# A change to a kernel

A Trainium2 kernel in Tile. Each change is traced through the code before it is run; then its result is given, and at the end why.

## The inputs

From the reference program:

~~~python
D_MODEL = 1024
BATCH = 1
SEQ = 256
DEPTH = 2
N_EVEN = (DEPTH + 1) // 2
N_ODD = DEPTH // 2
N_NORMS = 6
D_FF = ((8 * D_MODEL // 3 + 127) // 128) * 128
FFN_RES = 0.5
SB_HEADS = 8
SB_HEAD_DIM = 64
SB_WIDTH = SB_HEADS * SB_HEAD_DIM
SB_BLOCK = 128
CONV_CH = D_MODEL // 2
CONV_WIDTH = 31
EVEN_IN = 3 * SB_WIDTH + 2 * CONV_CH
EVEN_OUT = SB_WIDTH + CONV_CH
GLA_HEADS = 4
GLA_KEY = D_MODEL // 2
GLA_VAL = D_MODEL
GLA_DK = GLA_KEY // GLA_HEADS
GLA_DV = GLA_VAL // GLA_HEADS
GATE_RANK = 16
GATE_TAU = 16.0
GLA_CHUNK = 64
ODD_IN = 2 * GLA_KEY + 2 * GLA_VAL + GATE_RANK
NORM_EPS = 1e-6
DEPTH_2 = 1
N_HEADS_A = 8
HEAD_DIM_A = 64
ROT_DIM = HEAD_DIM_A // 4
ROPE_THETA = 500000.0
N_HEADS_IDX = 8
HEAD_DIM_IDX = 64
TOPK_MAX = 256
Q_BLOCK = 128
N_HEADS_R = 4
HEAD_DIM_RK = 128
HEAD_DIM_RV = 256
RET_CHUNK = 128
RET_THETA = 10000.0
D_FF_2 = 2816
NEG = -1e30
D_IN = sum(SPLIT_SIZES)
_drawn_inputs = setup_inputs
def setup_inputs(seed=0):
    out = dict(first_inputs(seed))
    for name, value in second_inputs(seed + 1).items():
        if name != "x":
            out[name + "_2"] = value
    return out
def setup_inputs(seed=0):
    import zlib
    import numpy as np
    out = dict(_drawn_inputs(seed))
    spreads = {}
    factors = {'conv_ln_b': 3.476,
     'gla_b_gate': 8.0,
     'b_ada_2': 8.0,
     'norm1_w_2': 8.0,
     'gn_w_2': 8.0,
     'norm2_w_2': 8.0,
     'final_norm_w_2': 2.85}
    for name, (base, spread) in spreads.items():
        noise = np.random.default_rng([zlib.crc32(name.encode()), seed]).standard_normal(out[name].shape)
        drawn = base * np.exp(spread * noise) if base else spread * noise
        out[name] = __import__('jax').numpy.asarray(drawn.astype(out[name].dtype))
    for name, factor in factors.items():
        out[name] = (out[name] * factor).astype(out[name].dtype)
    return out
~~~

## The kernel

This version passes the check below. Parts that the changes do not touch are left out, as marked.

~~~python
from contextlib import ExitStack
import numpy as np
import concourse.bass as bass
import concourse.tile as tile
from concourse import mybir
from concourse._compat import with_exitstack
F32 = mybir.dt.float32
F32R = mybir.dt.float32r
U8 = mybir.dt.uint8
AF = mybir.ActivationFunctionType
ALU = mybir.AluOpType
AX = mybir.AxisListType.X
S = 256
D = 1024
FF = 2816
NJ = FF // 256
EPS = 1e-6
NEG = -1e30
CW = 31
WCH = 1024
NRAW = 4
NS4 = 28
NS2 = 16
NH = 3
TB = (5, 6)
KO = (0, 4, 1, 5, 2, 6, 3, 7)
TD, TP, TC = (3, 2), 3, ((5, 6), (4, 6), (3, 6), (4, 6))
PRE = (1, 1, 2)
PRT = ((0, 0, 0), (1, 0, 0))
PRF = (0, 0, 2)
CT, CS = (2, 2), (0, 1)
CU = (0, 1, 2)
DEPTH = (14, (12, 9), (10, 10), (10, 10))
NT = 2
LO, CL = ((1, 0), (1, 1)), 1
SV = 3
NA = 3
LC = (1, 2, 1, 2, 2, 2, 2, 2)
NW = 8
KS = (1, 3, 5, 7)
TE = (2, 0, 4, 4)
HL = ((1, 1),)
W2 = dict(qa=0, ka=512, va=1024, iq=1536, ik=2048, iw=2112, qr=2120, kr=2632,
          vr=3144, gr=4168, ga=5192, gb=6216)
def constants():
# ... lines 46 to 81 left out
    c["c_rot"] = np.stack([np.tile(cos, (2, 1)), np.tile(sin, (2, 1))], 1)
    lg = np.log(np.float32(1.0) - np.float32(2.0) ** (-5.0 - np.arange(4, dtype=np.float32))).astype(np.float32)
# ... lines 84 to 92 left out
def weight_plan(a):
    plan = []
    def cols(name, w, c0, n, k0=0, nk=8):
        plan.append((name, w[k0 * 128:(k0 + nk) * 128, c0:c0 + n].rearrange("(k p) c -> p k c", p=128), nk, n))
    def tall(name, w, c0):
        for k0 in (0, 4):
            cols(name, w, c0, 256, k0, 4)
    def wide(name, w, c0=0, n=1024, nk=8):
        for cc in range(c0, c0 + n, 512):
            for k0 in range(0, nk, 2):
                cols(name, w, cc, 512, k0, 2)
    def tail(name, w):
        for k0 in range(0, 8, 2):
            for cc in (0, 512):
                cols(name, w, cc, 512, k0, 2)
    def ffn(wa, wb, b0, wo):
        for j in range(NJ + 1):
            if j == 0:
                for k0 in (0, 4):
                    cols("fa", wa, 0, 256, k0, 4)
                    cols("fb", wb, b0, 256, k0, 4)
            elif j < NJ:
                tall("fa", wa, j * 256)
                tall("fb", wb, b0 + j * 256)
            for i in range(2 if 0 < j <= NJ - NH else 2 * NH if j == NJ else 0):
                cols("fo", wo, 0, 1024, 2 * (min(j - 1, NJ - NH)) + i, 1)
# ... lines 119 to 163 left out
    def __init__(self, xh, xl):
        self.h, self.l = xh, xl
        self.r = None
        self.rb = None
@with_exitstack
def block_kernel(ctx: ExitStack, tc: tile.TileContext, a: dict, out: bass.AP, upto: int = 99):
    nc = tc.nc
    pe, act, dve, pool = nc.tensor, nc.scalar, nc.vector, nc.gpsimd
    const = ctx.enter_context(tc.tile_pool(name="const", bufs=1))
    raws = ctx.enter_context(tc.tile_pool(name="raws", bufs=NRAW))
    sm = ctx.enter_context(tc.tile_pool(name="sm", bufs=4))
    wk = ctx.enter_context(tc.tile_pool(name="wk", bufs=1))
    ps = ctx.enter_context(tc.tile_pool(name="ps", bufs=8, space=bass.MemoryType.PSUM))
    ctx.enter_context(tc.manual_schedule())
    def pb():
        return ps.tile([128, 512], F32, tag="pb", name="pb")
    def pp():
        return [pb(), pb()]
    def x8(shape, dt=F32R, name="x8"):
        return wk.tile(shape, dt, tag="x8", name=name, bufs=4)
    def s4(shape, dt=F32, name="s4"):
        return wk.tile(shape, dt, tag="s4", name=name, bufs=NS4)
    def s2(shape, dt=F32, name="s2"):
        return wk.tile(shape, dt, tag="s2", name=name, bufs=NS2)
# ... lines 188 to 191 left out
    def feed_dma(n):
        while pos["dma"] < min(n, len(plan)):
            i = pos["dma"]
            _, src, nk, n_ = plan[i]
            r = raws.tile([128, WCH], F32, tag="raw", name="raw")
            nc.sync.dma_start(r[:, :nk * n_].rearrange("p (k c) -> p k c", k=nk), src)
            raw_t[i] = r
            pos["dma"] += 1
    def feed_cv(n, lo_on=dve):
        while pos["cv"] < min(n, len(plan)):
# ... lines 202 to 218 left out
            pos["cv"] += 1
    def nxt(*names, ahead=True):
        i = pos["use"]
        for d_, nm in enumerate(names):
            assert plan[i + d_][0] == nm, (plan[i + d_][0], nm)
        n = i + len(names)
        feed_cv(max(n, min(i - 1 + pos["depth"], pos["cv"] + len(names) + 1)) if ahead else n)
        pos["use"] += len(names)
        for _ in names:
            for f in list(side):
                f()
        r = [cv_t.pop(i + d_) for d_ in range(len(names))]
        return r if len(r) > 1 else r[0]
    def catch_up(n, lo_on=dve):
        feed_cv(min(pos["use"] - 1 + pos["depth"], pos["cv"] + n), lo_on)
    def mm3(o, lh, ll, rh, rl, start, stop):
        pe.matmul(o, lh, rh, start=start, stop=False)
        pe.matmul(o, lh, rl, start=False, stop=False)
        pe.matmul(o, ll, rh, start=False, stop=stop)
    def tsl(t):
        return slice(t * 128, (t + 1) * 128)
    rows = const.tile([128, 3, 128], F32, name="rows")
    cols_ = const.tile([128, 3, 128], F32, name="cols")
    ident = const.tile([128, 128], F32, name="ident")
    ones = const.tile([128, 128], F32, name="ones")
    h = const.tile([128, 2, D], F32, name="h")
# ... lines 245 to 254 left out
    eps = const.tile([128, 1], F32, name="eps")
    dve.memset(eps, EPS)
    mhalf = const.tile([128, 4], F32, name="mhalf")
    dve.memset(mhalf, -0.5)
    def row_load(b, r0, src):
        pool.dma_start(rows[r0:r0 + src.shape[0], b, :], src)
    def col_load(b, n):
        p0 = pb()
        pe.transpose(p0[:, :n], rows[:n, b, :], ident[:n, :n])
        dve.tensor_copy(cols_[:, b, :n], p0[:, :n])
    def late_rows():
        row_load(2, 0, a["norm1_w_2"].rearrange("(k p) -> k p", p=128))
        row_load(2, 8, a["norm2_w_2"].rearrange("(k p) -> k p", p=128))
        row_load(2, 16, a["c_2"].rearrange("o (k p) -> (o k) p", p=128))
        row_load(2, 24, a["conv_dw_b"].rearrange("o (k p) -> (o k) p", p=128))
        row_load(2, 28, a["conv_ln_g"].rearrange("o (k p) -> (o k) p", p=128))
        row_load(2, 32, a["conv_ln_b"].rearrange("o (k p) -> (o k) p", p=128))
        row_load(2, 36, a["b_ada_2"].rearrange("(k p) -> k p", p=128))
        row_load(1, 0, a["conv_dw_w"][0].rearrange("w (k p) -> (w k) p", p=128))
    def gcol(l, n):
        c0 = (l * 6 + n) * 8
        return cols_[:, 0, c0:c0 + 8]
    def brow(src):
        t = s4([128, D], name="brow")
        pool.dma_start(t, bass.AP(tensor=src.tensor, offset=src.offset, ap=[[0, 128], [1, D]]))
        return t
    def rsqrt1(eng, ss, m, neps):
        v = sm.tile([128, 1], F32, tag="rs_v", name="rs_v")
        y = sm.tile([128, 1], F32, tag="rs_y", name="rs_y")
        eng.tensor_scalar(v, ss[:, 0:1], ss[:, 1:2], neps, op0=ALU.add, op1=ALU.add)
        eng.tensor_scalar(v, v, 4.0 ** -m, None, op0=ALU.mult)
        pool.tensor_tensor(y, v, mhalf[:, :1], op=ALU.pow)
        return y
    def rsqrtn(v, n):
        y = sm.tile([128, n], F32, tag="rn_y", name="rn_y")
        pool.tensor_tensor(y, v, mhalf[:, :n], op=ALU.pow)
        return y
    def sumsq1(ss, i, src, scale=1.0):
        sq = s2([128, 512], name="sq")
        act.activation(sq, src, AF.Square, scale=scale, accum_out=ss[:, i:i + 1])
    def sumsq(src2):
        ss = sm.tile([128, 2], F32, tag="ss", name="ss")
        for i in range(2):
            sumsq1(ss, i, src2[i])
        return ss
    def add_normed(t, f, gb, m, rin=None):
        tm = [s2([128, 512], name="tm") for _ in range(2)]
        def gain(i):
            g_ = gb[:, i * 512:(i + 1) * 512]
            if rin is None:
                dve.tensor_tensor(tm[i], f[i], g_, op=ALU.mult)
            else:
                dve.scalar_tensor_tensor(tm[i], in0=f[i], scalar=rin, in1=g_, op0=ALU.mult, op1=ALU.mult)
        def add(i):
            hv = h[:, t, i * 512:(i + 1) * 512]
            dve.scalar_tensor_tensor(hv, in0=tm[i], scalar=r, in1=hv, op0=ALU.mult, op1=ALU.add)
        ss = sm.tile([128, 2], F32, tag="ss", name="ss")
# ... lines 312 to 320 left out
    def add_gated(t, f, g):
        for i in range(2):
            hv = h[:, t, i * 512:(i + 1) * 512]
            tm = s2([128, 512], name="tm")
            dve.tensor_tensor(tm, f[i], g[:, i * 512:(i + 1) * 512], op=ALU.mult)
            dve.tensor_tensor(hv, hv, tm, op=ALU.add)
            if i == 0:
                yield
    def h_trans(nz, t, halves):
        if 0 in halves:
            nz.p = pp()
        for i in halves:
            for k in range(4):
                c0 = i * 512 + k * 128
                pe.transpose(nz.p[i][:, k * 128:(k + 1) * 128], h[:, t, c0:c0 + 128], ident)
    class Lazy:
        early = False
        def __init__(self, g):
            self.g = g
            self.x = Norm(x8([128, 8, S], name="xh"), x8([128, 8, S], name="xl"))
            self.x.r = [None, None]
        def trans(self, t, halves=(0, 1)):
            h_trans(self, t, halves)
        def spread(self, t=0):
            pass
        def evac(self, t):
            for k in KO:
                self.evac1(t, k)
        def evac1(self, t, k):
                x, sl = self.x, tsl(t)
                pk = self.p[k // 4][:, (k % 4) * 128:(k % 4 + 1) * 128]
                gk = self.g[:, k:k + 1]
                act.activation(x.h[:, k, sl], pk, AF.Copy, scale=gk)
                dve.scalar_tensor_tensor(x.l[:, k, sl], in0=pk, scalar=gk, in1=x.h[:, k, sl],
                                         op0=ALU.mult, op1=ALU.subtract)
        def scale(self, t):
            ss = sumsq([h[:, t, :512], h[:, t, 512:]])
            self.x.r[t] = rsqrt1(pool, ss, 5, D * EPS)
        def rows(self):
            p = pb()
            for t in range(2):
                pe.transpose(p[:, tsl(t)], self.x.r[t].to_broadcast([128, 128]), ident)
            self.x.rb = s2([128, S], name="rb")
            dve.tensor_copy(self.x.rb, p[:, :S])
    class Shifted:
        early = True
        def __init__(self, g, shift, fill):
            self.g, self.sh, self.fill = g, shift, fill
            self.x = Norm(x8([128, 8, S], name="xh"), x8([128, 8, S], name="xl"))
        def trans(self, t, halves=(0, 1)):
            h_trans(self, t, halves)
            if 1 not in halves:
                return
            self.r = rsqrt1(dve, sumsq([h[:, t, :512], h[:, t, 512:]]), 5, D * EPS)
            self.pg = [s2([128, 4, 128], name="pg") for _ in range(2)]
            for k in range(8):
                act.activation(self.pg[k // 4][:, k % 4], self.p[k // 4][:, (k % 4) * 128:(k % 4 + 1) * 128], AF.Copy,
                               scale=self.g[:, k:k + 1])
        def spread(self, t=0):
            if t:
                self.late = self.fill[1]()
            self.q = pb()
            pe.transpose(self.q[:, :128], self.r.to_broadcast([128, 128]), ident)
        def evac(self, t):
            x, sl = self.x, tsl(t)
            rb = self.q[:, None, :128]
            def scaled(k0, k1):
                v = self.pg[k0 // 4][:, k0 % 4:k0 % 4 + k1 - k0]
                dve.tensor_tensor(v, v, rb.to_broadcast([128, k1 - k0, 128]), op=ALU.mult)
# ... lines 390 to 399 left out
            (self.late if t else self.fill[0]())()
        def scale(self, t):
            pass
        def rows(self):
            pass
# ... lines 405 to 410 left out
        for _ in fin(0):
# ... lines 412 to 426 left out
        for _ in f1:
# ... lines 428 to 430 left out
    def rows_T(t, src, xh, xl, halves=(0, 1)):
        sl = tsl(t)
        p = {i: pb() for i in halves}
        for i in halves:
            for k in range(4):
                pe.transpose(p[i][:, k * 128:(k + 1) * 128], src[:, (4 * i + k) * 128:(4 * i + k + 1) * 128], ident)
        for i in halves:
            pk = p[i].rearrange("p (k c) -> p k c", k=4)
            act.activation(xh[:, 4 * i:4 * i + 4, sl], pk, AF.Copy)
            dve.tensor_tensor(xl[:, 4 * i:4 * i + 4, sl], pk, xh[:, 4 * i:4 * i + 4, sl], op=ALU.subtract)
    def split_sb(hi, lo, full):
        act.activation(hi, full, AF.Copy)
        dve.tensor_tensor(lo, full, hi, op=ALU.subtract)
    def wproj2(o, chs, x):
        for i in range(2):
            cs = slice(i * 128, (i + 1) * 128)
            for half in range(2):
                for k in range(4):
                    kk = 4 * half + k
                    mm3(o[:, i * S:(i + 1) * S], chs[half][0][:, k, cs], chs[half][1][:, k, cs],
                        x.h[:, kk], x.l[:, kk], kk == 0, kk == 7)
    def wp(name, x):
        p = pb()
        wproj2(p, nxt(name, name), x)
        return p
    def two(z):
        return z.rearrange("p (c s) -> p c s", c=2)
    def bc2(z):
        return z[:, None, :].to_broadcast([128, 2, S])
    def smm(o, t, ch, k0, nk, xh, xl):
        for k in range(ch[0].shape[1]):
            kk = k0 + k
            mm3(o, xh[:, kk, tsl(t)], xl[:, kk, tsl(t)], ch[0][:, k], ch[1][:, k], kk == 0, kk == nk - 1)
    def sproj(o, name, xh, xl, nk=8):
        for k0 in range(0, nk, 2):
            ch = nxt(name)
            for t in range(2):
                smm(o(t), t, ch, k0, nk, xh, xl)
    def sproj_ab(o, name, xh, xl, nk=8, mid=None):
        chs = nxt(*[name] * (nk // 2), ahead=mid is None)
        for t in range(2):
            for i, ch in enumerate(chs):
                if t == 0 and i == nk // 2 - 1 and mid:
                    mid.trans(1, [0])
                smm(o(t), t, ch, 2 * i, nk, xh, xl)
            if t == 0 and mid:
                mid.trans(1, [1])
                mid.evac(1)
                mid.scale(1)
                catch_up(CU[2])
# ... lines 481 to 485 left out
        def bank(t, n):
            f[t][n] = f[t][n] or pb()
            return f[t][n]
        def one(t, n, i):
            smm(bank(t, n), t, chs[i][n], 2 * i, 8, xh, xl)
# ... lines 491 to 509 left out
        def pieces():
            i0 = len(chs)
            cs = nxt(*[name] * (2 * (4 - i0)), ahead=False)
            for i in range(i0, 4):
                chs[i] = cs[2 * (i - i0):2 * (i - i0) + 2]
            return lambda t: [(lambda n=n, i=i: one(t, n, i)) for n in range(2) for i in todo[t][n]]
        return f, part, pieces
    mod = const.tile([128, 48], F32, name="mod")
    part = const.tile([128, 192], F32, name="part")
    sc = const.tile([128, 8], F32, name="sc")
    ada = {"i": 0, "acc": None}
    w_ada = a["w_ada_2"]
    NAD = 96
# ... lines 523 to 544 left out
    def ada_sum():
        if "fold" in ada:
            p = pb()
            pe.matmul(p[:, :192], ada.pop("fold"), part, start=True, stop=True)
            pv = p[:, :192].rearrange("p (c g) -> p c g", g=4)
            for g in range(4):
                ps_ = slice(32 * g, 32 * g + 32)
                dve.tensor_tensor(mod[ps_], pv[ps_, :, g], cols_[ps_, 2, 36:84], op=ALU.add)
    def gate_row(c0):
        g = s4([128, D], name="gate")
        def products(n):
            p = pb()
            for k in range(4):
                c = c0 + 4 * n + k
                pe.transpose(p[:, k * 128:(k + 1) * 128], mod[:, c:c + 1].to_broadcast([128, 128]), ident)
            return lambda: act.activation(g[:, n * 512:(n + 1) * 512], p, AF.Copy)
        return g, [lambda: products(0), lambda: products(1)]
# ... lines 562 to 564 left out
        def split_h(u):
            hh, hl = s2([128, 2, S], F32R, name="hh"), s2([128, 2, S], F32R, name="hl")
            split_sb(hh, hl, u)
            return hh, hl
# ... lines 569 to 598 left out
        def fpart(j, i, ch, t, n):
            hh, hl = hp[j]
            cs = slice(n * 512, (n + 1) * 512)
            mm3(f[t][n], hh[:, i, tsl(t)], hl[:, i, tsl(t)], ch[0][:, 0, cs], ch[1][:, 0, cs],
                j == 0 and i == 0, j == NJ - 1 and i == 1)
# ... lines 604 to 639 left out
        def pieces(t):
            def part(j, n):
                for i in range(2):
                    fpart(j, i, cho[2 * (j - NJ + NH) + i], t, n)
            return [(lambda j=j, n=n: part(j, n)) for n in range(2) for j in range(NJ - NH, NJ)]
        return f, pieces
    def even_mixer(nz):
# ... lines 647 to 703 left out
        def conv_some(n=None, m=TP):
            if n is None:
                n = TD[len(calls) % len(TD)]
                calls.append(n)
            for q, n_ in ((dq, n), (aq, m)):
                for _ in range(min(n_, len(q))):
                    tap(*q.pop(0))
# ... lines 711 to 731 left out
        qT, kT = s4([128, 4, S], name="qT"), s4([128, 4, S], name="kT")
        st = {}
        def qk(c, mid=()):
            p = wp("hq", x)
            for f in mid:
                f()
            dve.scalar_tensor_tensor(qT[:, 2 * c:2 * c + 2], in0=two(p), scalar=0.125, in1=bc2(x.rb),
                                     op0=ALU.mult, op1=ALU.mult)
            p = wp("hk", x)
            dve.tensor_tensor(kT[:, 2 * c:2 * c + 2], two(p), bc2(x.rb), op=ALU.mult)
        def logits(hp, pz, last):
            for i in range(2):
                pe.matmul(pz[i][:, :384], idr, zmask, start=True, stop=False)
            for c0, c1, s_ in ((0, 256, 0), (256, 384, 128)):
                for i in range(2):
                    o = 64 * i
                    pe.matmul(pz[i][:, c0:c1], kT[o:o + 64, hp, s_:s_ + 128], qT[o:o + 64, hp, s_:],
                              start=False, stop=last and c0 > 0)
        def z_(hp):
            pz = pp()
            logits(hp, pz, True)
            st[hp] = pz
        def e_(hp):
            pz = st[hp]
            e = s4([128, 2, 384], name="ze")
            for i in range(2):
                act.activation(e[:, i], pz[i][:, :384], AF.Abs)
            act.activation(e, e, AF.Exp, scale=-1.0)
            act.activation(e, e, AF.Ln, bias=1.0)
            conv_some(TE[hp], 0)
            for i in range(2):
                dve.scalar_tensor_tensor(e[:, i], in0=pz[i][:, :384], scalar=0.0, in1=e[:, i],
                                         op0=ALU.max, op1=ALU.add)
            st[hp] = pz, e
        def c_(hp):
            pz, e = st[hp]
            w = s4([128, 2, 384], name="zw")
            logits(hp, pz, False)
            for i in range(2):
                pe.matmul(pz[i][:, 0:256], ntri, e[:, i, 0:256], start=False, stop=False)
                pe.matmul(pz[i][:, 128:256], nones, e[:, i, 256:384], start=False, stop=False)
                pe.matmul(pz[i][:, 256:384], ntri, e[:, i, 256:384], start=False, stop=True)
            for i in range(2):
                act.activation(w[:, i], pz[i][:, :384], AF.Exp)
            st[hp] = w
        def o_(hp):
            w = st.pop(hp)
            po = pb()
            for i in range(2):
                o = 64 * i
                hs = slice((2 * hp + i) * 64, (2 * hp + i + 1) * 64)
                pe.matmul(po[o:o + 64, 0:256], v[:, 0, hs], w[:, i, :256], start=True, stop=False)
                pe.matmul(po[o:o + 64, 128:256], v[:, 1, hs], w[:, i, 256:], start=False, stop=True)
            act.activation(mh[:, hp], po[:, :S], AF.Copy)
            dve.tensor_tensor(ml[:, hp], po[:, :S], mh[:, hp], op=ALU.subtract)
        pm, pq = [], []
        def conv_mean():
            pm.append(pb())
            for c in range(4):
                pe.matmul(pm[0][:, :S], mean1, y[:, c], start=c == 0, stop=c == 3)
            for c in range(4):
                dve.tensor_tensor(y[:, c], y[:, c], pm[0][:, :S], op=ALU.subtract)
                act.activation(y2[:, c], y[:, c], AF.Square)
        def conv_var():
# ... lines 796 to 804 left out
            dve.scalar_tensor_tensor(t, in0=t, scalar=0.5, in1=rs, op0=ALU.mult, op1=ALU.mult)
            dve.scalar_tensor_tensor(rs, in0=t, scalar=1.5, in1=rs, op0=ALU.subtract, op1=ALU.mult, reverse0=True)
            for c in range(4):
                dve.tensor_tensor(y[:, c], y[:, c], rs, op=ALU.mult)
            for c in range(4):
                act.activation(y2[:, c], y[:, c], AF.Silu, scale=cols_[:, 2, 28 + c:29 + c],
                               bias=cols_[:, 2, 32 + c:33 + c])
                split_sb(mh[:, 4 + c], ml[:, 4 + c], y2[:, c])
        def z01():
            for hp in range(2):
                z_(hp)
                e_(hp)
# ... lines 817 to 832 left out
        conv_some(99, 99)
        part(HL, True)
        y2 = s4([128, 4, S], name="y2")
        c_(2)
# ... lines 837 to 843 left out
    def odd_mixer(nz):
        x = nz.x
        pos["depth"] = DEPTH[2][1]
        sc_ = s4([128, 2, 4, 128], name="scores")
        sx = s2([128, 4, 128], name="cross")
        v = [s4([128, D], name="v") for _ in range(2)]
        def evac_v(pv, n):
            for t in range(2):
                act.activation(v[t][:, n * 512:(n + 1) * 512], pv[t], AF.Copy, scale=x.r[t])
        pv = pp()
        sproj_ab(lambda t: pv[t], "gv", x.h, x.l, mid=nz)
        evac_v(pv, 0)
        sel = s2([128, 8, 128], U8, name="sel")
# ... lines 857 to 868 left out
        pool.memset(sc_, 0.0)
        pl = pb()
        ch = nxt("gl")
        for k in range(8):
            mm3(pl[:16, :S], ch[0][:, k], ch[1][:, k], x.h[:, k], x.l[:, k], k == 0, k == 7)
        act.preload_act_table_set("natural_log_exp_and_others")
        qT, kT = s4([128, 4, S], name="qT"), s4([128, 4, S], name="kT")
        def qk(c):
            p = wp("gq", x)
            if c == 0:
                nz.rows()
                dve.tensor_tensor(glr[:16], pl[:16, :S], x.rb[:16], op=ALU.mult)
            dve.scalar_tensor_tensor(qT[:, 2 * c:2 * c + 2], in0=two(p), scalar=128 ** -0.5, in1=bc2(x.rb),
                                     op0=ALU.mult, op1=ALU.mult)
            p = wp("gk", x)
            dve.tensor_tensor(kT[:, 2 * c:2 * c + 2], two(p), bc2(x.rb), op=ALU.mult)
        qk(0)
        lev = s2([128, 2, 256], F32R, name="lev")
        act.activation(lev, lr, AF.Copy)
        act.activation(sel, sf, AF.Copy)
        del lr, sf
        pu = pp()
        for t in range(2):
            pe.matmul(pu[t], glr[:17, tsl(t)], wg[:17], start=True, stop=True)
        ge = s4([128, 2, 512], name="ge")
        for t in range(2):
            act.activation(ge[:, t], pu[t], AF.Abs)
        act.activation(ge, ge, AF.Exp, scale=-1.0)
        act.activation(ge, ge, AF.Ln, bias=1.0)
        for t in range(2):
# ... lines 899 to 902 left out
        def keep_level(l, p):
            for t in range(2):
                dve.copy_predicated(sc_[:, t], sel[:, l:l + 1].to_broadcast([128, 4, 128]),
                                    p[t].rearrange("p (h c) -> p h c", h=4))
        cs, last = s4([128, 4, S], name="cs"), s4([128, 4, S], name="last")
        exs = {}
        def gate_sums():
            for t in range(2):
                p = pp()
                for hd in range(4):
                    o = p[hd // 2][:, (hd % 2) * 256:(hd % 2 + 1) * 256]
                    hs = slice(hd * 128, (hd + 1) * 128)
                    pe.matmul(o, gh[:, t, hs], lev[:, t], start=True, stop=False)
                    pe.matmul(o, gl[:, t, hs], lev[:, t], start=False, stop=True)
                for i in range(2):
                    pv = p[i].rearrange("p (h l c) -> p h l c", h=2, l=2)
                    act.activation(cs[:, 2 * i:2 * i + 2, tsl(t)], pv[:, :, 0], AF.Copy)
                    act.activation(last[:, 2 * i:2 * i + 2, tsl(t)], pv[:, :, 1], AF.Exp)
        def halves(z, n):
            z = z.rearrange("p h s -> p (h s)").rearrange("p (b u i) -> p b u i", u=2, i=n)
            return z[:, :, 0], z[:, :, 1]
        def with_qk(e, n, eng):
            (e0, e1), k0, q1 = halves(e, n), halves(kT, n)[0], halves(qT, n)[1]
            eng.tensor_tensor(e0, e0, k0, op=ALU.mult)
            eng.tensor_tensor(e1, e1, q1, op=ALU.mult)
        def decay(l):
# ... lines 929 to 931 left out
            ex = exs[l // 2][:, l % 2]
            (e0, e1), (c0, c1) = halves(ex, n), halves(cs, n)
            mid = c0[:, :, n - 1:n].to_broadcast([128, 512 // n, n])
            pool.tensor_tensor(e0, mid, c0, op=ALU.subtract)
            if l:
                pool.tensor_tensor(e1, c1, mid, op=ALU.subtract)
# ... lines 938 to 942 left out
        def level(l):
            p = pp()
            if l == 8:
                e = last
                for hd in range(4):
                    pe.matmul(p[0][:, hd * 128:(hd + 1) * 128], e[:, hd, :128], e[:, hd, 128:], start=True, stop=True)
                act.activation(sx.rearrange("p h c -> p (h c)"), p[0], AF.Copy)
                return
            e = exs[(l - 1) // 2][:, (l - 1) % 2] if l else None
            if l == 1:
                for t in range(2):
                    for hd in range(4):
                        c0 = t * 128
                        pe.matmul(p[0][0:64, (4 * t + hd) * 64:(4 * t + hd + 1) * 64], e[:, hd, c0:c0 + 64],
                                  e[:, hd, c0 + 64:c0 + 128], start=True, stop=True)
                act.activation(sc_[0:64, :, :, 64:128], p[0][0:64].rearrange("p (t h c) -> p t h c", t=2, h=4), AF.Copy)
                return
            for t in range(2):
                for hd in range(4):
                    o = p[t][:, hd * 128:(hd + 1) * 128]
                    if l == 0:
                        pe.matmul(o, kT[:, hd, tsl(t)], qT[:, hd, tsl(t)], start=True, stop=True)
                    else:
                        pe.matmul(o, e[:, hd, tsl(t)], e[:, hd, tsl(t)], start=True, stop=True)
            keep_level(l, p)
        sr = [s4([128, D], name="sr") for _ in range(2)]
        def evac_r(pv, n, *ts):
            for t in ts:
                act.activation(sr[t][:, n * 512:(n + 1) * 512], pv[t], AF.Silu, scale=x.r[t])
        def gain_r(n, *ts):
            for t in ts:
                rv = sr[t][:, n * 512:(n + 1) * 512].rearrange("p (h c) -> p h c", h=2)
                pool.tensor_tensor(rv, rv, gn[:, None, :].to_broadcast([128, 2, 256]), op=ALU.mult)
        gate_sums()
        level(0)
        steps = [lambda: decay(0), lambda: with_qk(last, 128, dve), lambda: decay(1), lambda: decay(2), lambda: level(1),
                 lambda: decay(3), lambda: level(8), lambda: level(2), lambda: level(3), lambda: decay(4),
                 lambda: level(4), lambda: decay(5), lambda: level(5), lambda: decay(6), lambda: level(6)]
        cuts = list(LC)
        def some_steps():
            for _ in range(cuts.pop(0) if cuts else 0):
                steps.pop(0)()
        side.append(some_steps)
        pv = pp()
        sproj(lambda t: pv[t], "gv", x.h, x.l)
        evac_v(pv, 1)
        pv = pp()
        sproj(lambda t: pv[t], "gr", x.h, x.l)
        evac_r(pv, 0, 0, 1)
        side.remove(some_steps)
# ... lines 993 to 995 left out
        oh, ol = x8([128, 8, S], name="oh"), x8([128, 8, S], name="ol")
        po = [pp(), pp()]
        def pov(t, hd):
            return po[t][hd // 2][:, (hd % 2) * 256:(hd % 2 + 1) * 256]
        rn, oy = [], [s4([128, D], name="oy") for _ in range(2)]
        for t in range(2):
            for hd in range(4):
                vs = slice(hd * 256, (hd + 1) * 256)
                if t:
                    pe.matmul(pov(t, hd), sx[:, hd], v[0][:, vs], start=True, stop=False)
                pe.matmul(pov(t, hd), sc_[:, t, hd], v[t][:, vs], start=not t, stop=True)
            ss = sm.tile([128, 4], F32, tag="ss4", name="ss4")
            for hd in range(4):
                sq = s2([128, 512], name="sq")
                act.activation(sq[:, :256], pov(t, hd), AF.Square, accum_out=ss[:, hd:hd + 1])
            v2 = sm.tile([128, 4], F32, tag="v4", name="v4")
            dve.tensor_scalar(v2, ss, 1.0 / 256, EPS, op0=ALU.mult, op1=ALU.add)
            rn.append(rsqrtn(v2, 4))
            if t == 0:
                gain_r(0, 0, 1)
        def gated(t, n):
            for hd in (2 * n, 2 * n + 1):
                vs = slice(hd * 256, (hd + 1) * 256)
                dve.scalar_tensor_tensor(oy[t][:, vs], in0=pov(t, hd), scalar=rn[t][:, hd:hd + 1], in1=sr[t][:, vs],
                                         op0=ALU.mult, op1=ALU.mult)
        pv1 = pp()
        chs = nxt(*["gr"] * 4)
        for t in range(2):
# ... lines 1024 to 1037 left out
    def second(nz):
# ... lines 1039 to 1043 left out
        for t in range(2):
            pv = pp()
            for i, ch in enumerate(chs):
                smm(pv[0], t, ch, 2 * i, 8, x.h, x.l)
# ... lines 1048 to 1066 left out
        nc.sync.dma_start(rope, a["c_rope"])
        nc.sync.dma_start(causal, a["c_causal"])
        nc.sync.dma_start(rot, a["c_rot"])
        turned = [s2([128, 2, S], name="turned") for _ in range(2)]
        for z in turned:
            pool.memset(z, 0.0)
        turns = []
        def rope_in(p):
            m, n = p.shape[0], p.shape[1]
            xs = s2([128, 2, S], name="xs")
            act.activation(xs[:m, :n], p, AF.Copy)
            pf = turned[len(turns) % 2]
            turns.append(1)
            for b in (0, 64):
                src = b if m == 128 else 0
                pool.dma_start(pf[b:b + 8, :n], xs[src + 8:src + 16, :n])
                pool.dma_start(pf[b + 8:b + 16, :n], xs[src:src + 8, :n])
            if m == 64:
                pool.dma_start(xs[64:128, :n], xs[0:64, :n])
            return xs, pf
        def roped(dst, xs):
            xs, pf = xs
            n = dst.shape[1]
            t1 = s2([128, 2, S], name="rt1")
            t2 = s2([128, 2, S], name="rt2")
            dve.tensor_tensor(t1[:, :n], xs[:, :n], rope[:, 0:1].to_broadcast([128, n, S]), op=ALU.mult)
            dve.tensor_tensor(t2[:, :n], pf[:, :n], rope[:, 1:2].to_broadcast([128, n, S]), op=ALU.mult)
            dve.tensor_tensor(dst, t1[:, :n], t2[:, :n], op=ALU.add)
        iqT, ikT, iws = s4([128, 4, S], name="iqT"), s2([128, S], name="ikT"), s2([128, 2, 8], name="iws")
        ch = nxt("ik")
        p = pp()
        for k in range(8):
            mm3(p[0][:72, :S], ch[0][:, k], ch[1][:, k], x.h[:, k], x.l[:, k], k == 0, k == 7)
        iwT = s2([128, S], name="iwT")
        dve.tensor_scalar(iwT[64:72], p[0][64:72, :S], float(np.float32(8 ** -0.5)), None, op0=ALU.mult)
        xk = rope_in(p[0][:64, None, :S])
        xq = rope_in(two(wp("iq", x)))
        for t in range(2):
            pe.transpose(p[1][:, t * 8:(t + 1) * 8], iwT[64:72, tsl(t)], ident[64:72, 64:72])
        dve.tensor_copy(iws, p[1][:, :16].rearrange("p (t h) -> p t h", t=2))
        xq1 = wp("iq", x)
        roped(ikT[:, None, :], xk)
        xq1 = rope_in(two(xq1))
        kb = s2([128, 2, S], name="kb")
        tasks = []
        def index_scores(t):
            n = (t + 1) * 128
            scr = s2([128, S], name="score")
            def scores(hq):
                p = pp()
                rl = s2([128, 2, S], name="relu")
                for i in range(2):
                    o = 64 * i
                    pe.matmul(p[i][:, :n], iqT[o:o + 64, hq, tsl(t)], ikT[o:o + 64, :n], start=True, stop=True)
                for i in range(2):
                    act.activation(rl[:, i, :n], p[i][:, :n], AF.Relu, scale=0.125)
                    w = iws[:, t, 2 * hq + i:2 * hq + i + 1]
                    if hq == 0 and i == 0:
                        dve.tensor_scalar(scr[:, :n], rl[:, i, :n], w, 0.0, op0=ALU.mult, op1=ALU.add)
                    else:
                        dve.scalar_tensor_tensor(scr[:, :n], in0=rl[:, i, :n], scalar=w, in1=scr[:, :n],
                                                 op0=ALU.mult, op1=ALU.add)
            def top8():
                m8 = sm.tile([128, 8], F32, tag="m8", name="m8")
                dve.max(out=m8, in_=scr[:, :n])
                dve.match_replace(out=scr[:, :n], in_to_replace=m8, in_values=scr[:, :n], imm_value=-3e38)
            def keep():
                dve.tensor_scalar(kb[:, t, :n], scr[:, :n], -2e38, NEG, op0=ALU.is_gt, op1=ALU.mult)
                dve.tensor_tensor(kb[:, t, n - 128:n], kb[:, t, n - 128:n], causal, op=ALU.min)
            def diag():
                dve.tensor_tensor(scr[:, n - 128:n], scr[:, n - 128:n], causal, op=ALU.add)
            return [(lambda hq=hq: scores(hq)) for hq in range(4)] + [diag] + [top8] * 8 + [keep]
        ta, tb = index_scores(0), index_scores(1)
        for i in range(len(ta)):
            tasks += [tb[i], ta[i]]
        def some_tasks(n=NT):
            for _ in range(min(n, len(tasks))):
                tasks.pop(0)()
        qk = {}
        for c in range(2):
            for nm_ in ("rq", "rk"):
                px = two(wp(nm_, x))
                if len(qk) == 0:
                    roped(iqT[:, 0:2], xq)
                elif len(qk) == 1:
                    roped(iqT[:, 2:4], xq1)
                    side.append(some_tasks)
                t1 = s2([128, 2, S], name="rt1")
                t2 = s2([128, 2, S], name="rt2")
                dve.tensor_tensor(t1, px, rot[:, 0:1].to_broadcast([128, 2, S]), op=ALU.mult)
                dve.tensor_tensor(t2, px, rot[:, 1:2].to_broadcast([128, 2, S]), op=ALU.mult)
                o = s2([128, 2, S], name=nm_)
                pool.tensor_tensor(o[:, 0], t1[:, 0], t2[:, 1], op=ALU.subtract)
                pool.tensor_tensor(o[:, 1], t2[:, 0], t1[:, 1], op=ALU.add)
                qk[nm_, c] = o
        for c in range(2):
            nc.sync.dma_start(dec[c], a["c_dec"][:, 2 * c:2 * c + 2])
        for n in range(2):
            if n:
                pv = pp()
                sproj(lambda t: pv[t], "rv", x.h, x.l)
                for t in range(2):
                    act.activation(vr[t][:, n * 512:(n + 1) * 512], pv[t], AF.Copy)
            rsc = dec[n]
            p = pp()
            q_, k_ = qk["rq", n], qk["rk", n]
            for c0, c1, sk, sq in ((0, 256, slice(0, 128), slice(0, 256)), (256, 384, slice(128, 256), slice(128, 256))):
                for u in range(2):
                    for i in range(2):
                        o = 64 * i
                        pe.matmul(p[i][:, c0:c1], k_[o:o + 64, u, sk], q_[o:o + 64, u, sq], start=u == 0, stop=u == 1)
            for i in range(2):
                dve.tensor_tensor(rsc[:, i], p[i][:, :384], rsc[:, i], op=ALU.mult)
        gw = brow(a["gn_w_2"])
        sg = [s4([128, D], name="sgr") for _ in range(2)]
        for n in range(2):
            pv = pp()
            sproj(lambda t: pv[t], "rg", x.h, x.l)
            for t in range(2):
                sv = sg[t][:, n * 512:(n + 1) * 512]
# ... lines 1187 to 1189 left out
        def ret_out(t):
            po = pp()
            for hd in range(4):
                o = po[hd // 2][:, (hd % 2) * 256:(hd % 2 + 1) * 256]
                vs = slice(hd * 256, (hd + 1) * 256)
                w = dec[hd // 2][:, hd % 2]
                if t:
                    pe.matmul(o, w[:, 128:256], vr[0][:, vs], start=True, stop=False)
                    pe.matmul(o, w[:, 256:384], vr[1][:, vs], start=False, stop=True)
                else:
                    pe.matmul(o, w[:, 0:128], vr[0][:, vs], start=True, stop=True)
            pov = [po[hd // 2][:, (hd % 2) * 256:(hd % 2 + 1) * 256] for hd in range(4)]
            bs = sm.tile([128, 4, 6], F32, tag="bs", name="bs")
            mv = sm.tile([128, 4, 2], F32, tag="mv", name="mv")
            for hd in range(4):
                dve.bn_stats(bs[:, hd], pov[hd])
            for hd in range(4):
                dve.bn_aggr(mv[:, hd], bs[:, hd])
            v4 = sm.tile([128, 4], F32, tag="v4", name="v4")
            dve.tensor_scalar(v4, mv[:, :, 1], EPS, None, op0=ALU.add)
            r = rsqrtn(v4, 4)
            nmr = sm.tile([128, 4], F32, tag="nmr", name="nmr")
            dve.scalar_tensor_tensor(nmr, in0=mv[:, :, 0], scalar=-1.0, in1=r, op0=ALU.mult, op1=ALU.mult)
            oy = s4([128, D], name="oy")
            for hd in range(4):
                vs = slice(hd * 256, (hd + 1) * 256)
                act.activation(oy[:, vs], pov[hd], AF.Identity, scale=r[:, hd:hd + 1], bias=nmr[:, hd:hd + 1])
            dve.tensor_tensor(oy, oy, sg[t], op=ALU.mult)
            return oy
        qT, kT = s4([128, 4, S], name="qT"), s4([128, 4, S], name="kT")
        oy = []
        for c in range(2):
            p = wp("qa", x)
            if c:
                roped(qT[:, 0:2], xq)
            xq = rope_in(two(p))
            oy.append(ret_out(c))
            p = wp("ka", x)
            if c:
                roped(kT[:, 0:2], xk)
            xk = rope_in(two(p))
        side.remove(some_tasks)
        some_tasks(99)
        mh, ml = s4([128, 4, S], F32R, name="mh"), s4([128, 4, S], F32R, name="ml")
        lgs = {}
        def logits(hq, t):
            n = (t + 1) * 128
            p = pp()
            for i in range(2):
                o = 64 * i
                pe.matmul(p[i][:, :n], qT[o:o + 64, hq, tsl(t)], kT[o:o + 64, hq, :n], start=True, stop=True)
            lg = s2([128, 2, S], name="logit")
            for i in range(2):
                dve.scalar_tensor_tensor(lg[:, i, :n], in0=p[i][:, :n], scalar=0.125, in1=kb[:, t, :n],
                                         op0=ALU.mult, op1=ALU.add)
            nm = sm.tile([128, 2], F32, tag="nm", name="nm")
            dve.tensor_reduce(nm, lg[:, :, :n], axis=AX, op=ALU.max, negate=True)
            lgs[hq, t] = lg, nm
        def probs(hq, t):
            n = (t + 1) * 128
            lg, nm = lgs[hq, t]
            su = sm.tile([128, 2], F32, tag="su", name="su")
            for i in range(2):
                act.activation(lg[:, i, :n], lg[:, i, :n], AF.Exp, bias=nm[:, i:i + 1], accum_out=su[:, i:i + 1])
            ri = sm.tile([128, 2], F32, tag="ri", name="ri")
            dve.reciprocal(ri, su)
            for i in range(2):
                pool.tensor_scalar(lg[:, i, :n], lg[:, i, :n], ri[:, i:i + 1], None, op0=ALU.mult)
        pts = {}
        def probs_T(hq, t):
            n = (t + 1) * 128
            lg, _ = lgs.pop((hq, t))
            if t == 0:
                pts[hq] = s4([128, 2, 384], name="pT")
            w = pts[hq]
            pt = two(pb())
            for i in range(2):
                for b in range(t + 1):
                    pe.transpose(pt[:, i, b * 128:(b + 1) * 128], lg[:, i, b * 128:(b + 1) * 128], ident)
            if t == 0:
                act.activation(w[:, :, :128], pt[:, :, :128], AF.Copy)
            else:
                act.activation(w[:, :, 128:], pt[:, :, :n], AF.Copy)
        def att_out(hq):
            w = pts.pop(hq)
            po = pb()
            for i in range(2):
                o = 64 * i
                hs = slice((2 * hq + i) * 64, (2 * hq + i + 1) * 64)
                pe.matmul(po[o:o + 64, 0:256], va[:, 0, hs], w[:, i, 0:256], start=True, stop=False)
                pe.matmul(po[o:o + 64, 128:256], va[:, 1, hs], w[:, i, 256:384], start=False, stop=True)
            act.activation(mh[:, hq], po[:, :S], AF.Copy)
            dve.tensor_tensor(ml[:, hq], po[:, :S], mh[:, hq], op=ALU.subtract)
        att = [[]]
        att.append([lambda: rows_T(0, oy[0], oh, ol), lambda: roped(qT[:, 2:4], xq)])
        att.append([lambda: rows_T(1, oy[1], oh, ol), lambda: roped(kT[:, 2:4], xk)])
        for u in range(11):
            att.append([(probs_T, u - 2), (logits, u)])
            att.append([(probs, u)] + ([(att_out, u - 3)] if u % 2 else []))
        def some_att(n=1):
            for _ in range(min(n, len(att))):
                for f in att.pop(0):
                    if not isinstance(f, tuple):
                        f()
                    elif 0 <= f[1] < 8:
                        f[0](f[1] // 2, *([f[1] % 2] if f[0] is not att_out else []))
        gbt = [s4([128, D], name="gb") for _ in range(2)]
        def gates(dst, name, n):
            pv = pp()
            sproj(lambda t: pv[t], name, x.h, x.l)
            for t in range(2):
                act.activation(dst[t][:, n * 512:(n + 1) * 512], pv[t], AF.Sigmoid)
# ... lines 1302 to 1304 left out
        for n in range(2):
            pv = pp()
            sproj(lambda t: pv[t], "rp", oh, ol)
            for t in range(2):
                gv = gbt[t][:, n * 512:(n + 1) * 512]
# ... lines 1310 to 1314 left out
        some_att(99)
        f = [pp(), pp()]
        sproj(lambda t: f[t][0], "ap", mh, ml, nk=4)
        chs = nxt("ap", "ap")
        xh3, xl3 = x8([128, 8, S], name="wh"), x8([128, 8, S], name="wl")
        for t in range(2):
            for i in range(2):
                smm(f[t][1], t, chs[i], 2 * i, 4, mh, ml)
            for n in range(2):
                gv = ga[t][:, n * 512:(n + 1) * 512]
                dve.tensor_tensor(gv, f[t][n], gv, op=ALU.mult)
                dve.tensor_tensor(gv, gv, gbt[t][:, n * 512:(n + 1) * 512], op=ALU.add)
        for t in range(2):
            rows_T(t, ga[t], xh3, xl3)
        f, _, pieces = sproj_tail("wo", xh3, xl3)
        return f, pieces()
    def dump():
        for t in range(2):
            nc.sync.dma_start(out[0, t * 128:(t + 1) * 128, :], h[:, t])
    def sc_init():
        act.activation(sc, cols_[:, 2, 16:24], AF.Silu)
    started = []
    def each():
        started.append(1)
        if len(started) == 1:
            late_rows()
            return
        if len(started) == 2:
            col_load(1, 124)
            col_load(2, 84)
            sc_init()
        for _ in range(NA):
            ada_step()
    nz = Lazy(gcol(0, 0))
    warm = pb()
    for _ in range(NW):
        pe.matmul(warm[:, :128], ones, ones, start=True, stop=True)
    col_load(0, 96)
    nz.trans(0)
# ... lines 1354 to 1365 left out
    pos["cv"] = 4
    nz.scale(0)
    for i in range(6):
        l, s = divmod(i, 3)
# ... lines 1370 to 1379 left out
        else:
            assert ada["i"] == NAD
            A1 = const.tile([128, 8], F32, name="A1")
            dve.scalar_tensor_tensor(A1, in0=mod[:, 8:16], scalar=1.0, in1=cols_[:, 2, 0:8], op0=ALU.add, op1=ALU.mult)
            g1, fill = gate_row(16)
            nz = Shifted(A1, mod[:, 0:8], fill)
        boundary(pieces, lambda t: add_normed(t, f[t], gb, 5 if s == 1 else 4, rin[t]), nz, PRT[l] if s == 1 else PRF)
        if upto == i:
            dump()
# ... lines 1389 to 1391 left out
    A2 = const.tile([128, 8], F32, name="A2")
    dve.scalar_tensor_tensor(A2, in0=mod[:, 32:40], scalar=1.0, in1=cols_[:, 2, 8:16], op0=ALU.add, op1=ALU.mult)
    g2, fill = gate_row(40)
    nz = Shifted(A2, mod[:, 24:32], fill)
    boundary(pieces, lambda t: add_gated(t, f[t], g1), nz, PRE)
    if upto == 6:
        dump()
# ... lines 1399 to 1401 left out
    for t in range(2):
        for q in pieces(t):
            q()
        for _ in add_gated(t, f[t], g2):
# ... lines 1406 to 1410 left out
        r = rsqrt1(dve, ss, 5, D * EPS)
        act.activation(y[1], y[1], AF.Copy, scale=r)
        dve.tensor_scalar(y[0], y[0], r, None, op0=ALU.mult)
        for i, eng in enumerate((nc.sync, act)):
            eng.dma_start(out[0, t * 128:(t + 1) * 128, i * 512:(i + 1) * 512], y[i])
    assert pos["use"] == len(plan)
_INS = ['x', 'norm_g', 'ffn1_w_in', 'ffn1_w_out', 'ffn2_w_in', 'ffn2_w_out', 'hyb_w_in', 'hyb_w_out', 'conv_dw_w',
# ... lines 1418 to 1420 left out
def kernel(**inputs):
# ... lines 1422 to 1427 left out
    for name, v in given.items():
        arrays[f"in_{name}_dram"] = v
        args[name] = nc.dram_tensor(f"in_{name}_dram", v.shape, mybir.dt.from_np(v.dtype), kind="ExternalInput").ap()
    o = nc.dram_tensor("out_0_dram", (1, S, D), F32, kind="ExternalOutput").ap()
# ... lines 1432 to 1436 left out
~~~

## The check

Each version is built for the chip and then run in the instruction-level simulator with its race detector on. The run must end, and the outputs must be finite and agree with the reference within bounds. A version can fail by a data race, a semaphore race, a deadlock, NaN or inf, wrong values, a read of memory that it has not written, or a refusal by the build. The simulator fills memory that was never written with NaN and refuses most reads of bytes that still belong to an earlier tile. Tile gives a tile its slot at its first write; tiles of one tag take their slots in the order in which the code first writes them, while other ready work may be reordered; a deadlock over slots is found when the kernel is built. The race detector takes semaphore waits and drains, with what follows from them, as order. Queue order serves between TensorE's matmuls and transposes, except in the row-tile case below; on another engine it does not order a compute instruction's write after an earlier compute instruction's read, whatever the distance. It also counts as data races, when nothing orders them, two engines on one PSUM bank and 32-partition quadrant, reads included; two matmuls from different row tiles of one tiling mode into one bank and quadrant; and two Pool instructions in which different Q7 cores both read or both write the same 16 partitions, the cores being counted from each operand's start partition. A wait on an engine's compute instruction covers its earlier compute instructions. Most reads of SBUF or PSUM bytes last written under another tensor's name are refused, padding included.

## Change 1, to the kernel above

~~~diff
--- before.py
+++ after.py
@@ -1113,13 +1113,13 @@
             n = (t + 1) * 128
             scr = s2([128, S], name="score")
             def scores(hq):
-                p = pp()
+                p = two(pb())
                 rl = s2([128, 2, S], name="relu")
                 for i in range(2):
                     o = 64 * i
-                    pe.matmul(p[i][:, :n], iqT[o:o + 64, hq, tsl(t)], ikT[o:o + 64, :n], start=True, stop=True)
+                    pe.matmul(p[:, i, :n], iqT[o:o + 64, hq, tsl(t)], ikT[o:o + 64, :n], start=True, stop=True)
+                act.activation(rl[:, :, :n], p[:, :, :n], AF.Relu, scale=0.125)
                 for i in range(2):
-                    act.activation(rl[:, i, :n], p[i][:, :n], AF.Relu, scale=0.125)
                     w = iws[:, t, 2 * hq + i:2 * hq + i + 1]
                     if hq == 0 and i == 0:
                         dve.tensor_scalar(scr[:, :n], rl[:, i, :n], w, 0.0, op0=ALU.mult, op1=ALU.add)
@@ -1234,14 +1234,13 @@
         lgs = {}
         def logits(hq, t):
             n = (t + 1) * 128
-            p = pp()
+            p = two(pb())
             for i in range(2):
                 o = 64 * i
-                pe.matmul(p[i][:, :n], qT[o:o + 64, hq, tsl(t)], kT[o:o + 64, hq, :n], start=True, stop=True)
+                pe.matmul(p[:, i, :n], qT[o:o + 64, hq, tsl(t)], kT[o:o + 64, hq, :n], start=True, stop=True)
             lg = s2([128, 2, S], name="logit")
-            for i in range(2):
-                dve.scalar_tensor_tensor(lg[:, i, :n], in0=p[i][:, :n], scalar=0.125, in1=kb[:, t, :n],
-                                         op0=ALU.mult, op1=ALU.add)
+            dve.scalar_tensor_tensor(lg[:, :, :n], in0=p[:, :, :n], scalar=0.125,
+                                     in1=kb[:, t:t + 1, :n].to_broadcast([128, 2, n]), op0=ALU.mult, op1=ALU.add)
             nm = sm.tile([128, 2], F32, tag="nm", name="nm")
             dve.tensor_reduce(nm, lg[:, :, :n], axis=AX, op=ALU.max, negate=True)
             lgs[hq, t] = lg, nm
~~~

### Trace

1. The diff, hunk by hunk.
- Hunk 1, `scores(hq)` in `index_scores`: `p = pp()` (two tiles of tag `pb`, two PSUM banks) becomes `p = two(pb())` (one tile `[128, 512]` fp32, viewed as `[128, 2, 256]`). The matmul output moves from `p[i][:, :n]` to `p[:, i, :n]`. The operands `iqT[o:o + 64, ...]` and `ikT[o:o + 64, :n]` stay. The two Relu activations become one over `rl[:, :, :n]` and `p[:, :, :n]`, placed before the VectorE loop.
- Hunk 2, `logits(hq, t)` in `second`: the same change of `p` and of the matmul output. The two `scalar_tensor_tensor` instructions become one over `lg[:, :, :n]`, with `in1=kb[:, t:t + 1, :n].to_broadcast([128, 2, n])`.

2. Layout of the new `p`. `pb()` returns `ps.tile([128, 512], F32, tag="pb")`: 512 × 4 = 2048 bytes per partition, exactly one bank. `two` is `z.rearrange("p (c s) -> p c s", c=2)`, so `s` = 256. `p[:, 0, :n]` starts at column 0 and `p[:, 1, :n]` at column 256. For t = 0, n = 128: columns 0–127 and 256–383, bytes 0–511 and 1024–1535. For t = 1, n = 256: columns 0–255 and 256–511, bytes 0–1023 and 1024–2047. Both halves lie inside the tile, neither crosses the bank end, and both lie in the same bank.

3. The matmuls of `scores`, run by hand. `tasks += [tb[i], ta[i]]` puts `tb[0]` first, so the first call is `scores(0)` with t = 1, n = 256.
- i = 0: o = 0, `lhsT = iqT[0:64, 0, 128:256]`, `rhs = ikT[0:64, :256]`. K = 64 on partitions 0–63, M = 128, output `p[:, 0, :256]` on partitions 0–127.
- i = 1: o = 64, `lhsT = iqT[64:128, 0, 128:256]`, `rhs = ikT[64:128, :256]`. K = 64 on partitions 64–127, M = 128, output `p[:, 1, :256]` on partitions 0–127.
The second call, `ta[0]`, has t = 0 and the same partitions with n = 128. A middle call (hq = 2) and the last (hq = 3, t = 0) differ only in `hq` and n.

4. Which tiles of the array do these use? The Trainium skill, "TensorE: Matmul & The Clock Gate", states that a matmul's row tile follows the start partition of its SBUF operands, and that matmuls in distinct row groups run at the same time, starting a few nanoseconds apart. Here i = 0 is the row tile at 0 and i = 1 the row tile at 64, both 64 rows by 128 columns, hence one tiling mode. Both write all four quadrants, partitions 0–127.

5. Does anything order the i = 1 matmul after the i = 0 matmul? They are neighbours on the TensorE queue: the loop body holds only `o = 64 * i` and `pe.matmul(...)`. The i = 1 matmul reads `iqT` and `ikT`, which `roped` wrote before either matmul, so a wait on those inputs says nothing about the completion of the i = 0 matmul. It reads nothing that i = 0 produces. The activation that formerly stood after the matmuls was in a separate loop, so no reader lies between them in either version. Tile gives two TensorE instructions queue order only, and the check states that queue order does not serve across row tiles. The old code kept them apart through `p[0]` and `p[1]`, two live tiles in two banks; the change removes exactly that separation.

6. Do disjoint columns help? The Trainium skill, "PSUM — Partial Sum Buffer", states that different row tiles cannot access one bank at the same time, that software has to synchronise them, and that two such writes into one bank and quadrant raise the collision error at four or more fp32 columns. It also says to guard by bank and quadrant, not by address. With n = 128 or 256 columns, one bank and all four quadrants shared, the pair meets the detector's rule on two matmuls from different row tiles. This is a data race, present in each of the eight `scores` calls on any schedule.

7. The matmuls of `logits`. The order from `att` is u = 0 to 7, giving (hq, t) = (0, 0), (0, 1), ..., (3, 1). For u = 0: `qT[0:64, 0, 0:128]` with `kT[0:64, 0, :128]` into columns 0–127, then `qT[64:128, 0, 0:128]` with `kT[64:128, 0, :128]` into columns 256–383 of the same bank. For u = 7 the columns are 0–255 and 256–511. The same unordered pair of row tiles occurs eight more times, after the `scores` calls, since `some_tasks(99)` precedes the attention steps.

8. Written-bits. Both matmuls carry `start=True, stop=True`. The second start clears the bits of the whole bank, but only bits, and no later matmul accumulates onto columns 0–255. Apart from the collision, the data of head i = 0 would survive, so no separate wrong-value fault arises here.

9. The merged Relu. It reads `p[:, :, :n]`, which for t = 0 is columns 0–127 and 256–383, precisely the columns written in step 2; the unwritten columns 128–255 and 384–511 are skipped. It writes `rl[:, :, :n]`, and the loop then reads `rl[:, i, :n]` for i = 0 and 1, both covered by that one write. ScalarE may read PSUM in fp32, and it is the only reader of the bank, with a dependency on both matmuls.

10. The merged `scalar_tensor_tensor`. One tensor input, `p`, is in PSUM and the other, `kb`, in SBUF from partition 0, with an immediate scalar 0.125, which respects the limit of one PSUM tensor input. `kb[:, t:t + 1, :n]` has shape `[128, 1, n]` and is broadcast along a free dimension. `keep()` writes `kb[:, t, :n]` for the same t and n before `some_tasks(99)` returns, so every element read was written under that name. The `tensor_reduce` that follows reads `lg[:, :, :n]`, now written whole by one instruction, and both heads still receive the same mask row.

11. Slots. Each call now takes one `pb` slot of the eight instead of two, released after a single reader. `rl` and `lg` remain one `s2` tile per call, so demand on PSUM falls and SBUF use is unchanged. The rotation of banks shifts for later tiles; `boundary` and `sproj_tail` are partly left out and are not judged.

12. Weighing. Bounds, written-bits, coverage of reads and operand legality all close in steps 2 and 8–10. The one fault is certain on every schedule: two matmuls from row tiles 0 and 64 write one bank and the same quadrants with only queue order between them. It is met first in `scores(0)` for t = 1, at the i = 1 matmul into `p[:, 1, :256]`, and again in `logits`. The forecast is a failure by data race, a PSUM bank conflict.

Verdict before the run: it fails with a data race (chance of passing: 4 in 100).

### Result

The version failed with a data race.

~~~text
PsumBankConflict: PSUM bank conflict (core 0): PE WRITE(pb_11435) and the earlier PE WRITE(pb_11435) both use PSUM bank 5, partitions 0-31, and nothing orders them: the earlier instruction is PE instruction #6999 and engine PE is only synchronized with PE instructions through #6902. PSUM collision: two Tensor Engine matmuls from different row tiles (stationary operands at SBUF partitions 0 and 64, tiling mode 64x128) write the same PSUM bank quadrant (partitions 0-127 and 0-127) without ordering. The PE array runs different row tiles of one tiling mode concurrently; on trn2 this is NRT error 1004 (PSUM_COLLISION) at 4 or more fp32 columns per matmul and silently wrong sums at 1-2 columns.
Prior Instruction I-11437 :  PE Matmult wait:S[DVE_49]>=983 out=[dt.float32@pb_11435_set:[[512, 128], [1, 256]]] in=[dt.float32@ikT_11054_set:[[256, 64], [1, 256]], dt.float32@iqT_11053_set+128:[[1024, 64], [1, 128]]] start_tensor_calc=True stop_tensor_calc=True tile_size=(64, 128) tile_position=(0, 0) 
Current Instruction I-11438 :  PE Matmult out=[dt.float32@pb_11435_set+256:[[512, 128], [1, 256]]] in=[dt.float32@ikT_11054_set+16384:[[256, 64], [1, 256]], dt.float32@iqT_11053_set+65664:[[1024, 64], [1, 128]]] start_tensor_calc=True stop_tensor_calc=True tile_size=(64, 128) tile_position=(64, 0)  update:S[PE_49]+=2
Current Instruction Traceback:
  File
~~~

## Trying a fix

Steps 4 to 6 found this: the message's PE instruction #6999, at tile position (0, 0), and I-11438, at (64, 0), are the two `scores` matmuls into `pb_11435`, bank 5. A read between them makes the second wait; `logits` (step 7) needs the same.

~~~diff
--- before.py
+++ after.py
@@ -1119,4 +1119,6 @@
                     o = 64 * i
                     pe.matmul(p[:, i, :n], iqT[o:o + 64, hq, tsl(t)], ikT[o:o + 64, :n], start=True, stop=True)
+                    if i == 0:
+                        act.activation(rl[:, 0, :1], p[:, 0, :1], AF.Relu, scale=0.125)
                 act.activation(rl[:, :, :n], p[:, :, :n], AF.Relu, scale=0.125)
                 for i in range(2):
@@ -1239,5 +1241,7 @@
                 o = 64 * i
                 pe.matmul(p[:, i, :n], qT[o:o + 64, hq, tsl(t)], kT[o:o + 64, hq, :n], start=True, stop=True)
-            lg = s2([128, 2, S], name="logit")
+                if i == 0:
+                    lg = s2([128, 2, S], name="logit")
+                    dve.tensor_copy(lg[:, 0, :1], p[:, 0, :1])
             dve.scalar_tensor_tensor(lg[:, :, :n], in0=p[:, :, :n], scalar=0.125,
                                      in1=kb[:, t:t + 1, :n].to_broadcast([128, 2, n]), op0=ALU.mult, op1=ALU.add)
~~~

Each one-column read waits for the first matmul, and Tile's bank tracking makes the second matmul wait for that read, so both row tiles are ordered in one bank. The merged instruction later overwrites the column. No tile is added; `rl` and `lg` only take their slots one matmul earlier. The risks are a missing bank dependency over disjoint columns, or a fault in the left-out code from the changed rotation of banks. Chance of passing: 83 in 100.

The patched version passed the check.

The pass confirms that a reader between the two matmuls orders them, although it reads other columns of the bank than the second one writes. It does not prove either hunk alone, and the patched version was not run on a chip. The patch cures the fault and keeps one bank and the merged reads. It gives up the overlap of the two row tiles and adds one small read to each `scores` and `logits` call.

## Why change 1 failed

The deciding rule stands in the Trainium skill, "PSUM — Partial Sum Buffer": different row tiles of one tiling mode may not write one bank and quadrant unordered, even at disjoint columns. Before the change, `pp()` gave each matmul of the equally unordered pair its own bank.

A chip would be harmed: that page reports error 1004 at 4 or more fp32 columns, and these matmuls write 128 or 256 (not run on a chip).

The trace in hindsight. Step 6 decided the case, resting on the single bank of step 2, the row tiles at 0 and 64 of step 4 and the missing wait of step 5. The message confirms the pair from step 3: `scores(0)`, t = 1, n = 256, second output at column 256.

The patched version keeps the merged Relu and the broadcast `kb` operand of steps 9 and 10, and its pass bears out their values within the bounds. The `logits` conflict of step 7 was never reported by a run, since the first one stopped in `scores` and the patch mended both. Step 11 set aside the partly left-out `boundary` and `sproj_tail`; the finding did not depend on them, and the patched version passed with the shifted rotation of banks.

To carry over. When a change packs two matmul outputs into one PSUM bank, compare the start partitions of their SBUF operands: if they differ (here 0 and 64) in one tiling mode and the outputs share a quadrant, disjoint columns and queue order do not separate them. Either give each row tile its own bank or make the second matmul wait for the first, for instance through a read of the bank between them. Outputs from the same row tile do not collide in this way and can share the bank, as long as no start flag clears the written-bits of a sum still open there.
